# Transformer decoder stack with linear, block and window attention, PEER and FFN

A Trainium2 kernel in raw Bass, and a series of changes to it. Each change is traced through the code, then its result is given.

Each engine has a hand-written program over shared SBUF buffers and eight PSUM banks. PE work is cut into numbered jobs: the last PE instruction of job `j` raises `pe_done`, the Vector engine waits for `j + 1` (for `tap2_done` in the `up` jobs), empties bank `j % 8` and raises `evac_done`, and the PE reuses a bank only after `evac_done` reaches `j - 7`. The SP queue loads weights into slots of `W`, while the Pool queue gathers PEER rows for 16 units into `ubuf` and `vbuf` behind `idx_ready`, `dots_done` and `rows_summed`. Each FFN layer runs 11 passes over the two halves `UP[0]` and `UP[1]`, with convolution taps, Silu and a Pool product filling `HT`. A per-layer-embedding step follows, which transposes `PIN` into `PINT`, forms a gate and multiplies it with the `proj` matmuls.

## The inputs

The reference program's inputs, by name, type and shape:

~~~text
x: float32 [1, 256, 1024]
norm1_w: float32 [1, 1024]
w_in: float32 [1, 1024, 3088]
gla_w_alpha: float32 [1, 16, 256]
gla_b_alpha: float32 [1, 256]
gla_out_norm_w: float32 [1, 128]
moba_q_norm_w: float32 [1, 64]
moba_k_norm_w: float32 [1, 64]
mix_scale: float32 [1, 1024]
w_out: float32 [1, 1024, 1024]
norm2_w: float32 [1, 1024]
peer_w_query: float32 [1, 1024, 2048]
peer_subkeys: float32 [1, 8, 2, 128, 128]
peer_u: float32 [1, 16384, 1024]
peer_v: float32 [1, 16384, 1024]
p_2: float32 [2, 1, 256, 256]
mix_norm_2: float32 [2, 1024]
ab_w_in_2: float32 [1, 1024, 3584]
hg_lb_logits_2: float32 [1, 512]
hg_out_norm_2: float32 [1, 128]
ab_w_out_2: float32 [1, 1024, 1024]
c_w_in_2: float32 [1, 1024, 1536]
q_norm_2: float32 [1, 64]
k_norm_2: float32 [1, 64]
sinks_2: float32 [1, 16]
rel_bias_2: float32 [32, 16]
c_w_out_2: float32 [1, 1024, 1024]
ffn_norm_2: float32 [2, 1024]
ffn_up_2: float32 [2, 1024, 5632]
ffn_conv_2: float32 [2, 3, 5632]
ffn_conv_b_2: float32 [2, 5632]
ffn_down_2: float32 [2, 2816, 1024]
ple_norm_2: float32 [2, 1024]
ple_gate_2: float32 [2, 1024, 1024]
ple_proj_2: float32 [2, 256, 1024]
~~~

## The kernel

This version passes the check below. Parts that the changes do not touch are left out, as marked.

~~~python
from contextlib import ExitStack
import numpy as np
import concourse.bass as bass
from concourse import mybir
F32 = mybir.dt.float32
U32 = mybir.dt.uint32
ALU = mybir.AluOpType
ACT = mybir.ActivationFunctionType
AX = mybir.AxisListType.X
P = 128
D = 1024
S = 256
TT = S // P
KC = D // P
EPS = 1e-6
NEG = -1e30
GH, GDK, GDV, GRANK, CH = 4, 64, 128, 16, 64
MH, HD = 8, 64
PH, NKEYS, TOPK = 8, 128, 16
UNITS = TT * PH
SWH, SWKV, WIN, NBUCK = 16, 4, 128, 32
DFF = 2816
FT = DFF // P
PLE = 256
LEVELS = [1, 2, 4, 8, 16, 32]
BANK = 512
PLAN = [("vecs", 1), ("conv", 1), ("relb", 1), ("norm0", 4), ("win", 12), ("gr", 1),
# ... lines 28 to 40 left out
J, N = {}, {}
# ... lines 42 to 45 left out
END = {k: J[k] + N[k] for k in J}
def shape_constants():
# ... lines 48 to 51 left out
    def put(name, a):
        at[name] = (sum(c.shape[1] for c in cols), a.shape[1])
        cols.append(a.astype(np.float32))
# ... lines 55 to 70 left out
    put("iota", np.tile(np.arange(TOPK), (P, 1)))
# ... lines 72 to 84 left out
    outside = np.tile(np.where(band, 0.0, NEG), (SWH, 1)).astype(np.float32)
    return small, at, levels, onehot, outside
def build(nc, a, out, at):
    ctx = ExitStack()
    with ctx:
        sems = {}
        def sem(name):
            if name not in sems:
                sems[name] = ctx.enter_context(nc.semaphore(name))
            return sems[name]
        def sb(name, shape, dt=F32):
            return ctx.enter_context(nc.sbuf_tensor(name, shape, dt))
        SLOT = 4096
        W = sb("weights", [P, 7 * SLOT])
        X = sb("x_res", [P, TT, D])
        XN = sb("x_norm", [P, TT, D])
        XNT = sb("x_normT", [P, KC, S])
        PROJ = sb("proj", [P, 7168])
        A = sb("work_a", [P, 4096])
        B = sb("work_b", [P, 4096])
        C = sb("consts", [P, sum(n for _, n in at.values())])
        VEC = sb("vec_cols", [P, 72])
        CONV = sb("conv_cols", [P, 2, 4 * 2 * FT])
        GAIN = sb("gain_rows", [P, 2 * GDV + 4 * HD])
        ALB = sb("alpha_bias", [P, GH * GDK])
        SINK = sb("sink_rows", [P, SWH])
        SS = sb("stats", [P, 96])
        SCR = W[:, 6 * SLOT:7 * SLOT]
        PS = ctx.enter_context(nc.psum_tensor("ps", [P, 8, BANK], F32))
        def const(name):
            o, n = at[name]
            return C[:, o:o + n]
# ... lines 117 to 121 left out
        NORM_COL = {0: 0, 1: None, 2: 8, 3: 24, 4: 40, 5: 16, 6: 32, 7: 48}
        MIX_COL = {0: 56, 1: None, 2: None}
        LB_GAIN, HG_GAIN = GAIN[:, 0:GDV], GAIN[:, GDV:2 * GDV]
        QK_GAIN = [GAIN[:, 2 * GDV + n * HD:2 * GDV + (n + 1) * HD] for n in range(4)]
# ... lines 126 to 128 left out
        BIAS = PROJ[:, 3072:7168].rearrange("p (h s) -> p h s", h=SWH)
        HT = PROJ[:, 0:FT * S].rearrange("p (c t) -> p c t", c=FT)
        flatT = XNT[:, :, :].rearrange("p c t -> p (c t)")
        KZ = flatT.rearrange("p (t v n) -> p t v n", t=TT, v=8)
        KZT = B[:, 0:2048].rearrange("p (v t) -> p v t", v=8)
        QT = B[:, 2048:4096].rearrange("p (v t) -> p v t", v=8)
        PB = A[:, 0:2048]
        PT = A[:, 2048:4096].rearrange("p (b t) -> p b t", t=P)
        ST = SCR[:, 0:1536].rearrange("p (c h v) -> p c h v", c=3, h=4)
        KSC = SCR[:, 1536:3072].rearrange("p (c n) -> p c n", c=3)
        LEV = SCR[:, 3328:4096].rearrange("p (l t) -> p l t", l=6)
        DEC = SS[:, 40:56]
        UTW = B[:, 0:16]
        W_GR = B[:, 3072:3072 + KC * GRANK].rearrange("p (c n) -> p c n", c=KC)
        W_ALPHA = B[0:GRANK, 3328:3584]
        GRT = B[0:GRANK, 3584:3840]
# ... lines 145 to 149 left out
        AT = B[:, 2048:3072].rearrange("p (t h n) -> p t h n", t=TT, h=4)
        gDECR = A[:, 2560:2568]
        OUTN = A[:, 0:1024].rearrange("p (t n) -> p t n", t=TT)
        SQ = A[:, 1024:2048].rearrange("p (t n) -> p t n", t=TT)
        OH = B[0:NBUCK, 0:384]
        RB = B[0:NBUCK, 384:400]
        OUTSIDE = B[0:SWH, 400:784]
        BROW = B[0:SWH, 784:1168]
        VROW = B[0:72, 1200:1328]
        CROW = [B[0:2 * 2 * FT, 1328 + P * n:1328 + P * (n + 1)] for n in range(4)]
        qT = A[:, :].rearrange("p (u t) -> p u t", u=16)
        SKN = B[:, 2048:4096].rearrange("p (u n) -> p u n", u=16)
        SKT = B[:, 0:2048].rearrange("p (u n) -> p u n", u=16)
        SCORE = PROJ[:, 0:4096]
        N2W = PROJ[:, 4096:5120]
        DIAG = PROJ[:, 5120:6144].rearrange("p (q k n) -> p q k n", q=2, k=4)
        R = PROJ[:, 6144:7168]
# ... lines 167 to 179 left out
        RI = sb("route_idx", [P, 96], U32)
# ... lines 181 to 185 left out
        NU, NV = 8, 16
# ... lines 187 to 197 left out
        UP = [SCR[:, n * 2048:(n + 1) * 2048].rearrange("p (c g n) -> p c g n", c=KC, g=2) for n in range(2)]
        WD = W[:, 0:FT * D].rearrange("p (c n) -> p c n", c=FT)
        CT = A[:, 0:1024].rearrange("p (q n) -> p q n", q=2)
        GATE = A[:, 2048:4096].rearrange("p (t n) -> p t n", t=TT)
        PIN = B[:, 0:1024].rearrange("p (l t n) -> p l t n", l=2, t=TT)
        PINT = B[:, 1024:1536].rearrange("p (c t) -> p c t", c=2)
        PTMP = B[:, 2048:2560]
        PER = 3 * P - 1
        bias_scratch = nc.dram_tensor("bias_scratch", (SWH, P * PER), F32, kind="Internal").ap()
# ... lines 207 to 211 left out
        def cols512(m, c0, n=512):
            return m[:, c0:c0 + n].rearrange("(c p) n -> p c n", p=P)
# ... lines 214 to 217 left out
        CHUNKS = []
# ... lines 219 to 229 left out
        LOAD_NO, SLOT_OF = {}, {}
# ... lines 231 to 236 left out
        def _(sp):
            def chunk(name, n, after=None):
                if after is not None:
                    sp.wait_ge(pe_done, after)
                s = SLOT_OF[name, n]
                src = [c for c in CHUNKS if c[0] == name and c[1] == n][0][3]
                dst = slot[s][:, 0:src.shape[1] * src.shape[2]].rearrange("p (c n) -> p c n", c=src.shape[1])
                sp.dma_start(dst, src).then_inc(w_loaded[s], 16)
# ... lines 245 to 255 left out
                sp.dma_start(CROW[2 * l + 1][0:2 * FT, :], taps[4 * FT:6 * FT, :]).then_inc(sem("conv_loaded"), 16)
                sp.dma_start(CROW[2 * l + 1][2 * FT:4 * FT, :],
                             a["ffn_conv_b_2"][l:l + 1, :].rearrange("k (c p) -> (k c) p", p=P)).then_inc(sem("conv_loaded"), 16)
            sp.dma_start(OH, a["c_onehot"]).then_inc(sem("rel_loaded"), 16)
            sp.dma_start(RB, a["rel_bias_2"]).then_inc(sem("rel_loaded"), 16)
            sp.dma_start(OUTSIDE, a["c_outside"]).then_inc(sem("rel_loaded"), 16)
            chunk("win", 1)
            sp.dma_start(W_GR, cols512(w_in, 1536, GRANK)).then_inc(sem("gr_loaded"), 16)
            sp.dma_start(W_ALPHA, a["gla_w_alpha"][0]).then_inc(sem("gr_loaded"), 16)
            for dst, src in ((LB_GAIN, a["gla_out_norm_w"]), (HG_GAIN, a["hg_out_norm_2"]), (QK_GAIN[0], a["moba_q_norm_w"]),
                             (QK_GAIN[1], a["moba_k_norm_w"]), (QK_GAIN[2], a["q_norm_2"]), (QK_GAIN[3], a["k_norm_2"]),
                             (ALB[:, :], a["gla_b_alpha"]), (SINK[:, :], a["sinks_2"])):
                sp.dma_start(dst, src[0].partition_broadcast(P)).then_inc(sem("gain_loaded"), 16)
            sp.dma_start(SCR[:, 3328:4096], a["c_levels"]).then_inc(sem("levels_loaded"), 16)
            for n in range(2, 6):
                chunk("win", n)
            sp.wait_ge(sem("bias_row"), 1)
            sp.dma_start(bias_scratch.rearrange("h (t u) -> h t u", u=PER),
                         BROW[:, 0:PER].unsqueeze(1).broadcast_to([SWH, P, PER])).then_inc(sem("bias_written"), 16)
            for n in range(2):
                chunk("wout", n, after=J["win"] + 2 * (n + 1))
            for n in range(4):
                chunk("query", n, after=J["win"] + 2 * (n + 3))
            sp.wait_ge(evac_done, END["mb_O1"])
            sp.dma_start(N2W, a["norm2_w"][0].partition_broadcast(P)).then_inc(sem("n2w_loaded"), 16)
            sp.dma_start(SKN, a["peer_subkeys"][0].rearrange("h q k d -> k (h q) d")).then_inc(sem("subkeys_loaded"), 16)
            sp.wait_ge(sem("dots_done"), 4 * UNITS)
            for n in range(6):
                chunk("ab", n, after=END["peer"])
            chunk("ab", 6, after=J["ab"] + 2)
            for n in range(2):
                chunk("about", n, after=J["ab"] + 2 * (n + 2))
            def ffn_loads(l, ready):
                def up_pair(i, first=False):
                    for q in range(2):
                        if not first:
                            sp.wait_ge(pe_done, i * 2 + (J[f"up{l}"] + q - 1))
                        src = up_w[l].rearrange("(c p) (g n) -> p c g n", p=P, g=2)
                        for g in range(2):
                            sp.dma_start(UP[q][:, :, g, :], src[:, :, g, bass.ds(i * (2 * P) + q * P, P)]).then_inc(up_loaded[q], 16)
                def down_pair(i):
                    sp.dma_start(W[:, bass.ds(i * 2048, 2048)].rearrange("p (c n) -> p c n", c=2),
                                 down_w[l, bass.ds(i * (2 * P), 2 * P), :].rearrange("(c p) n -> p c n", p=P)
                                 ).then_inc(sem("down_loaded"), 16)
                sp.wait_ge(evac_done, ready)
                up_pair(0, first=True)
                sp.wait_ge(pe_done, END["about" if l == 0 else "cout"])
                down_pair(0)
                with sp.Fori(1, FT // 2) as i:
                    up_pair(i)
                    down_pair(i)
            def ple_loads(l):
                for n in range(2):
                    sp.wait_ge(sem("down_rows"), 3 * l + n + 1)
                    chunk(f"gate{l}", n)
                sp.wait_ge(sem("down_rows"), 3 * l + 3)
                chunk(f"proj{l}", 0)
            ffn_loads(0, END["hg_O"])
            sp.dma_start(PIN[:, 0], a["p_2"][0, 0].rearrange("(t p) n -> p t n", p=P)).then_inc(sem("p_loaded"), 16)
            ple_loads(0)
            for n in range(3):
                chunk("c", n, after=END["down0"])
            sp.wait_ge(sem("bias_written"), 16)
            sp.dma_start(BIAS, bass.AP(bias_scratch.tensor, P - 1, [[PER - 1, P], [P * PER, SWH], [1, 2 * P]])
                         ).then_inc(sem("bias_loaded"), 16)
            for n in range(2):
                chunk("cout", n, after=J["gate0"] + 2 * (n + 1))
            ffn_loads(1, END["up0"])
            sp.dma_start(PIN[:, 1], a["p_2"][1, 0].rearrange("(t p) n -> p t n", p=P)).then_inc(sem("p_loaded"), 16)
            ple_loads(1)
            for t in range(TT):
                sp.wait_ge(sem("x_final"), t + 1)
                sp.dma_start(out[0, t * P:(t + 1) * P, :], X[:, t, :]).then_inc(sem("out_written"), 16)
            sp.wait_ge(sem("out_written"), 16 * TT)
        @block.gpsimd
        def _(pool):
            pool.wait_ge(pe_done, END["query"])
            def unit(u, q, first=False):
                def hold(s, value):
                    pool.wait_ge(sem(s), value)
                    if not isinstance(value, int):
                        pool.sem_inc(sem("gather_holds"))
                hold("idx_ready", u + 1)
                for b in range(4):
                    if not (first and b < 2):
                        hold("dots_done", u * 4 + (b - 1))
                    for k in range(4):
                        n = (4 * b + k) % NU
                        nc.gpsimd.indirect_dma_start(
                            out=ubuf[n], out_offset=None, in_=a["peer_u"][0],
                            in_offset=bass.IndirectOffsetOnAxis(ap=r_idx[:, q, 4 * b + k:4 * b + k + 1], axis=0)
                        ).then_inc(u_loaded[n], 16)
                    if not first:
                        hold("rows_summed", u * 4 + (b - 3))
                    for k in range(4):
                        n = 4 * b + k
                        nc.gpsimd.indirect_dma_start(
                            out=vbuf[n], out_offset=None, in_=a["peer_v"][0],
                            in_offset=bass.IndirectOffsetOnAxis(ap=r_idx[:, q, n:n + 1], axis=0)
                        ).then_inc(v_loaded[n], 16)
            unit(0, 0, first=True)
            unit(1, 1)
            with pool.Fori(1, UNITS // 2) as i:
                unit(i * 2, 0)
                unit(i * 2 + 1, 1)
            for l in range(2):
                with pool.Fori(0, FT // 2) as i:
                    for q in range(2):
                        pool.wait_ge(sem("silu_done"), i * 2 + (FT * l + q + 1))
                        nc.gpsimd.tensor_tensor(PROJ[:, bass.ds(i * (2 * S) + q * S, S)], CT[:, q, 0:S], CT[:, q, S:2 * S],
                                                ALU.mult).then_inc(sem("hidden_ready"), 1)
        @block.scalar
        def _(act):
            own = [0]
            def link(ins):
                own[0] += 1
                ins.then_inc(sem("act_chain"), 1)
                act.wait_ge(sem("act_chain"), own[0])
            root_no, rstd = [0], sem("root_done")
            def root(dst, src, n):
                root_no[0] += 1
                act.wait_ge(sem("sumsq_ready"), root_no[0])
                nc.scalar.activation(dst, src, ACT.Sqrt, bias=eps_col, scale=1.0 / n).then_inc(rstd, 1)
# ... lines 379 to 389 left out
            nc.scalar.activation(DEC[:, 0:8], gDECR, ACT.Exp).then_inc(sem("g_exp"), 1)
            act.wait_ge(evac_done, END["win"])
            nc.scalar.activation(proj_in[:, :, 1024:1536], proj_in[:, :, 1024:1536], ACT.Silu).then_inc(sem("silu_gate"), 1)
            root(SS[:, 16:24], SS[:, 8:16], GDV)
            root(SS[:, 56:88], SS[:, 8:40], HD)
            att_no = [0]
            def exp_unit(cols, sink=False):
                att_no[0] += 1
                act.wait_ge(sem("att_sub"), att_no[0])
                nc.scalar.activation(PB[:, 0:cols], PB[:, 0:cols], ACT.Exp).then_inc(sem("att_exp"), 1)
                if sink:
                    nc.scalar.activation(SS[:, 16:24], SS[:, 16:24], ACT.Exp).then_inc(sem("sink_exp"), 1)
# ... lines 402 to 404 left out
            def gate_exp(u):
                act.wait_ge(sem("top_ready"), u + 1)
                nc.scalar.activation(r_e, r_e, ACT.Exp).then_inc(sem("gate_exp"), 1)
            def gelu(u, b):
                act.wait_ge(sem("dots_done"), u * 4 + (b + 1))
                nc.scalar.activation(r_act[:, b % 2], r_dot[:, b % 2], ACT.Gelu).then_inc(sem("gelu_done"), 1)
            def diag(u, b, wait=True):
                act.wait_ge(sem("weights_ready"), u * 4 + (b + 1))
                if wait:
                    act.wait_ge(sem("rows_summed"), u * 4 + (b - 1))
                for k in range(4):
                    ins = nc.scalar.activation(DIAG[:, b % 2, k, :], ident, ACT.Copy, scale=r_wt[:, b % 2, k:k + 1])
                ins.then_inc(sem("diag_ready"), 1)
            def act_unit(u, first=False, last=False):
                for b in range(4):
                    gelu(u, b)
                    if b > 0:
                        diag(u, b - 1, wait=not (first and b <= 2))
                    elif not first:
                        diag(u - 1, 3)
                    if b == 1 and not last:
                        gate_exp(u + 1)
# ... lines 427 to 460 left out
            def act_ffn(l):
                j0 = J[f"up{l}"]
                with act.Fori(0, FT // 2) as i:
# ... lines 464 to 470 left out
                    for q in range(2):
                        act.wait_ge(evac_done, i * 2 + (j0 + q + 1))
                        nc.scalar.activation(CT[:, q, 0:S], CT[:, q, 0:S], ACT.Silu).then_inc(sem("silu_done"), 1)
                    act.wait_ge(sem("hidden_ready"), i * 2 + (FT * l + 2))
            def CT2(q, g, n):
                return CT[:, q, g * S:g * S + n]
            def act_ple(l):
                root(SS[:, 2:4], SS[:, 0:2], D)
                act.wait_ge(evac_done, END[f"gate{l}"])
                nc.scalar.activation(GATE, GATE, ACT.Sigmoid).then_inc(sem("ple_sigmoid"), 1)
            root(SS[:, 2:4], SS[:, 0:2], D)
# ... lines 482 to 491 left out
        def _(v):
            own, counts = [0], {}
            def step(ins, s=None, wait=True):
                s = s or "dve_chain"
                counts[s] = counts.get(s, 0) + 1
                ins.then_inc(sem(s), 1)
                if wait:
                    v.wait_ge(sem(s), counts[s])
            def bank(j):
                v.wait_ge(pe_done, j + 1)
                return PS[:, j % 8, :]
            def freed(ins, j, wait=False):
                ins.then_inc(evac_done, 1)
                if wait:
                    v.wait_ge(evac_done, j + 1)
            def bc(ap, n, axis=2):
                x = ap.unsqueeze(axis)
                shape = list(x.shape)
                shape[axis] = n
                return x.broadcast_to(shape)
            norm_no = [0]
            def reciprocal_root(dst, src):
                norm_no[0] += 1
                v.wait_ge(sem("root_done"), norm_no[0])
                step(nc.vector.reciprocal(dst, src))
            def transposed(j, n, dst, col=None):
                for m in range(n):
                    src = bank(j + m)[:, :].rearrange("p (c t) -> p c t", c=2)
                    d = dst[:, 2 * m:2 * m + 2, :]
                    if col is None:
                        freed(nc.vector.tensor_copy(d, src), j + m)
                    else:
                        freed(nc.vector.tensor_tensor(d, src, bc(VEC[:, col + 2 * m:col + 2 * m + 2], S), ALU.mult), j + m)
                v.wait_ge(evac_done, j + n)
            def norm(k, gain=None):
                for t in range(TT):
# ... lines 528 to 538 left out
            def evac_cols(j, n, dst, w=BANK):
                for m in range(n):
                    for t in range(TT):
                        freed(nc.vector.tensor_copy(dst[:, t, m * w:(m + 1) * w], bank(j + 2 * m + t)), j + 2 * m + t)
                v.wait_ge(evac_done, j + 2 * n)
            def add_residual(j, n):
                for m in range(n):
                    for t in range(TT):
                        d = X[:, t, m * BANK:(m + 1) * BANK]
                        freed(nc.vector.tensor_tensor(d, bank(j + 2 * m + t), d, ALU.add), j + 2 * m + t)
                v.wait_ge(evac_done, j + 2 * n)
            step(nc.vector.memset(SS[:, 95:96], EPS), "eps_ready")
            v.wait_ge(sem("const_loaded"), 16)
# ... lines 552 to 554 left out
            v.wait_ge(sem("rel_loaded"), 48)
            freed(nc.vector.tensor_tensor(BROW, bank(J["relb"])[0:SWH, 0:384], OUTSIDE, ALU.add), J["relb"], wait=True)
            step(nc.vector.tensor_copy(SS[0:1, 6:7], SS[0:1, 95:96]), "bias_row")
            v.wait_ge(sem("x_loaded"), 16)
# ... lines 559 to 563 left out
            freed(nc.vector.tensor_tensor(g2, bank(J["alpha"]).rearrange("p (t n) -> p t n", t=TT),
                                          bc(ALB[:, :], TT, 1), ALU.add), J["alpha"], wait=True)
            step(nc.vector.scalar_tensor_tensor(out=gE, in0=gG, scalar=-1.0, in1=gG, op0=ALU.mult, op1=ALU.max), "g_abs")
            v.wait_ge(sem("g_log"), 1)
# ... lines 568 to 590 left out
            def recurrence(kst, width, dec4, first_job, rows):
                for c in range(3):
                    step(nc.vector.tensor_scalar(KSC[:, c, 0:width], kst[:, c // 2], const("chunk_rows")[:, c % 2:c % 2 + 1], None,
                                                 ALU.mult), "kst_ready", wait=False)
                for c in range(3):
                    j = first_job + c
# ... lines 597 to 606 left out
            def head_norm(first_job, gain, gates, dst):
                for t in range(TT):
                    freed(nc.vector.tensor_copy(OUTN[:, t], bank(first_job + t)), first_job + t)
                v.wait_ge(evac_done, first_job + TT)
                step(nc.vector.tensor_tensor(SQ, OUTN, OUTN, ALU.mult))
                o4, q4 = (x.rearrange("p t (h n) -> p (t h) n", n=GDV) for x in (OUTN, SQ))
                step(nc.vector.tensor_reduce(SS[:, 8:16], q4, AX, ALU.add), "sumsq_ready")
                reciprocal_root(SS[:, 16:24], SS[:, 16:24])
                step(nc.vector.tensor_tensor(o4, o4, bc(SS[:, 16:24], GDV), ALU.mult))
                step(nc.vector.tensor_tensor(o4, o4, bc(gain, 8, 1), ALU.mult))
                step(nc.vector.tensor_tensor(dst, OUTN, gates, ALU.mult))
            v.wait_ge(sem("g_exp"), 4)
            KTMP = A[:, 3072:3584].rearrange("p (h n) -> p h n", h=4)
            gdec = DEC[:, 0:8].rearrange("p (j c) -> p j c", j=2)
            def gla_dec4(c):
                x = gdec[:, :, c].unsqueeze(2).unsqueeze(3).broadcast_to([P, 2, 2, GDV])
                return x.rearrange("p j h n -> p (j h) n") if False else x
            st_tmp = KTMP.rearrange("p (j h) n -> p j h n", j=2)
            def recurrence_gla():
                for c in range(3):
                    step(nc.vector.tensor_scalar(KSC[:, c, 0:256], gKST[:, c // 2], const("chunk_rows")[:, c % 2:c % 2 + 1], None,
                                                 ALU.mult), "kst_ready", wait=False)
                for c in range(3):
                    j = J["gla_U"] + c
# ... lines 631 to 642 left out
            def head_rms(view, n, ss, rs):
                sq = PSQ(n)
                step(nc.vector.tensor_tensor(sq, view, view, ALU.mult))
                for t in range(TT):
                    step(nc.vector.tensor_reduce(ss[:, t * n:(t + 1) * n], sq[:, t], AX, ALU.add),
                         "sumsq_ready" if t == TT - 1 else None)
                reciprocal_root(rs, rs)
            def PSQ(n):
                return A[:, 0:TT * n * HD].rearrange("p (t h n) -> p t h n", t=TT, n=HD)
            def softmax_unit(j0, tag, t, heads, add, dst, sink=None):
                nk = 1 if t == 0 else 2
                cols = nk * P
# ... lines 655 to 674 left out
                for m in range(2 * nk):
                    j = j0["P"] + m
                    freed(nc.vector.tensor_copy(PT[:, 4 * m:4 * m + 4, :], bank(j).rearrange("p (b t) -> p b t", b=4)), j)
                v.wait_ge(evac_done, j0["P"] + 2 * nk)
                src = bank(j0["O"]).rearrange("p (h n) -> p h n", h=8)
                freed(nc.vector.tensor_tensor(dst.rearrange("p (h n) -> p h n", h=8), src, bc(den, HD), ALU.mult), j0["O"], True)
            def copy_keys(view, heads):
                for par in range(2):
                    src = view.rearrange("p t (j h) n -> p t j h n", h=2)[:, :, :, par, :]
                    dst = KZ.rearrange("p t (j h) n -> p t j h n", h=2)[:, :, :, par, par * HD:(par + 1) * HD]
                    step(nc.vector.tensor_copy(dst, src), "keys_ready")
# ... lines 686 to 693 left out
            for t in range(TT):
# ... lines 695 to 697 left out
                tmp = [A[:, n * 512:(n + 1) * 512].rearrange("p (h n) -> p h n", h=16) for n in range(4)]
                step(nc.vector.tensor_tensor(tmp[0], x1, cos, ALU.mult), wait=False)
                step(nc.vector.tensor_tensor(tmp[1], x2, sin, ALU.mult), wait=False)
                step(nc.vector.tensor_tensor(tmp[2], x2, cos, ALU.mult), wait=False)
                step(nc.vector.tensor_tensor(tmp[3], x1, sin, ALU.mult))
                step(nc.vector.tensor_tensor(x1, tmp[0], tmp[1], ALU.subtract), wait=False)
                step(nc.vector.tensor_tensor(x2, tmp[2], tmp[3], ALU.add))
            step(nc.vector.memset(flatT, 0.0))
# ... lines 706 to 708 left out
            def causal(h0, n, cols):
                return bc(causal_add[:, 2 * P - cols:2 * P], n, 1)
# ... lines 711 to 724 left out
            def routed(u, q):
                n = [0]
                v.sem_clear(sem("route_step"))
                def then(ins):
                    n[0] += 1
                    ins.then_inc(sem("route_step"), 1)
                    v.wait_ge(sem("route_step"), n[0])
                def top16(vals, best, index, width):
                    then(nc.vector.max(best[:, 0:8], vals))
                    then(nc.vector.max_index(index[:, 0:8], best[:, 0:8], vals))
                    then(nc.vector.match_replace(r_w[:, 0:width], best[:, 0:8], vals, NEG))
                    then(nc.vector.max(best[:, 8:16], r_w[:, 0:width]))
                    then(nc.vector.max_index(index[:, 8:16], best[:, 8:16], r_w[:, 0:width]))
# ... lines 738 to 752 left out
                nc.vector.scalar_tensor_tensor(out=r_idx[:, q], in0=r_i[:, 0], scalar=float(NKEYS), in1=r_i[:, 1],
                                               op0=ALU.mult, op1=ALU.add).then_inc(sem("idx_ready"), 1)
                then(nc.vector.memset(SS[:, 6:7], 0.0))
                nc.vector.memset(SS[:, 7:8], 0.0).then_inc(sem("top_ready"), 1)
# ... lines 757 to 760 left out
            def dots(u, q, t, b):
                for k in range(4):
                    n = (4 * b + k) % NU
                    v.wait_ge(u_loaded[n], u * 32 + 16 * (1 + b // 2))
                    ins = nc.vector.tensor_tensor_reduce(out=ubuf[n], in0=ubuf[n], in1=XN[:, t], scale=1.0, scalar=0.0,
                                                         op0=ALU.mult, op1=ALU.add, accum_out=r_dot[:, b % 2, k:k + 1])
                ins.then_inc(sem("dots_done"), 1)
            def weights(u, q, b):
                v.wait_ge(sem("gelu_done"), u * 4 + (b + 1))
                nc.vector.tensor_tensor(r_wt[:, b % 2], r_act[:, b % 2], r_gate[:, q, 4 * b:4 * b + 4],
                                        ALU.mult).then_inc(sem("weights_ready"), 1)
            def vec_unit(u, q, t, first=False, last=False):
                for b in range(4):
                    if not (first and b < 2):
# ... lines 775 to 798 left out
            for t in range(TT):
                for m in range(2):
                    j = J["peer"] + 2 * t + m
                    d = X[:, t, m * BANK:(m + 1) * BANK]
                    freed(nc.vector.tensor_tensor(d, bank(j), d, ALU.add), j)
            v.wait_ge(evac_done, END["peer"])
            norm(2)
            evac_cols(J["ab"], 7, proj_ab)
# ... lines 807 to 868 left out
            for c in range(3):
                step(nc.vector.tensor_scalar(KSC[:, c], hKST[:, c // 2], const("chunk_rows")[:, c % 2:c % 2 + 1], None,
                                             ALU.mult), "kst_ready", wait=False)
            for c in range(3):
                j = J["hg_U"] + c
                freed(nc.vector.tensor_copy(ST[:, c], bank(j).rearrange("p (h n) -> p h n", h=4)), j, True)
                if c:
                    for h in range(4):
                        step(nc.vector.scalar_tensor_tensor(out=ST[:, c, h], in0=ST[:, c - 1, h],
                                                            scalar=hdec[:, h, c, CH - 1:CH], in1=ST[:, c, h],
                                                            op0=ALU.mult, op1=ALU.add), wait=(h == 3))
            step(nc.vector.memset(SS[:, 6:7], 0.0), "state_ready")
            v.wait_ge(sem("h_silu"), 2)
# ... lines 882 to 885 left out
            def vec_ffn(l, k):
                norm(k)
                j0 = J[f"up{l}"]
                with v.Fori(0, FT // 2) as i:
                    for q in range(2):
                        v.wait_ge(sem("tap2_done"), i * 2 + (FT * l + q + 1))
                        for tap in (1, 0):
# ... lines 893 to 895 left out
                            for g in range(2):
                                d = CT[:, q, g * S + n:(g + 1) * S]
                                ins = nc.vector.scalar_tensor_tensor(
                                    out=d, in0=PS[:, (j0 + q) % 8, g * S:(g + 1) * S - n],
                                    scalar=CONV[:, l, bass.ds(i * 2 + (tap * 2 * FT + g * FT + q), 1)], in1=d,
                                    op0=ALU.mult, op1=ALU.add)
                            ins.then_inc(sem("tap1_done") if tap else evac_done, 1)
                for t in range(TT):
                    for m in range(2):
                        j = J[f"down{l}"] + 2 * t + m
                        d = X[:, t, m * BANK:(m + 1) * BANK]
                        freed(nc.vector.tensor_tensor(d, bank(j), d, ALU.add), j)
                v.wait_ge(evac_done, END[f"down{l}"])
            def vec_ple(l, k):
                norm(k)
                transposed(J[f"pT{l}"], 1, PINT)
                evac_cols(J[f"gate{l}"], 2, GATE)
                v.wait_ge(sem("ple_sigmoid"), l + 1)
                for t in range(TT):
                    for m in range(2):
                        j = J[f"proj{l}"] + 2 * t + m
                        g = GATE[:, t, m * BANK:(m + 1) * BANK]
                        freed(nc.vector.tensor_tensor(g, bank(j), g, ALU.mult), j, True)
                        d = X[:, t, m * BANK:(m + 1) * BANK]
                        step(nc.vector.tensor_tensor(d, d, g, ALU.add), "x_final" if l == 1 and m == 1 else None)
# ... lines 921 to 940 left out
                def biased(h0, n, cols, base=8 * hg_):
                    return BIAS[:, base + h0:base + h0 + n, 2 * P - cols:2 * P]
# ... lines 943 to 950 left out
        def _(pe):
            def bank(j):
                if j >= 8:
                    pe.wait_ge(evac_done, j - 7)
                return PS[:, j % 8, :]
            def transposes(j, blocks):
                b = bank(j)
                for n, src in enumerate(blocks):
                    ins = pe.transpose(b[:, n * P:(n + 1) * P], src, ident)
                ins.then_inc(pe_done, 1)
            def norm_T(j, src=None):
                s = src if src is not None else XN
                for m in range(4):
                    transposes(j + m, [s[:, t, (2 * m + c) * P:(2 * m + c + 1) * P] for c in range(2) for t in range(TT)])
            xn_no = [0]
            def norm(k):
                xn_no[0] += TT
                pe.wait_ge(sem("xn_ready"), xn_no[0])
                norm_T(J[f"norm{k}"])
            def loaded(name, n):
                pe.wait_ge(w_loaded[SLOT_OF[name, n]], LOAD_NO[name, n])
            def dense(name, chunks, ready):
                pe.wait_ge(evac_done, ready)
                for n in range(chunks):
                    loaded(name, n)
                    for t in range(TT):
                        b = bank(J[name] + 2 * n + t)
                        for c in range(KC):
                            ins = pe.matmul(b, XNT[:, c, t * P:(t + 1) * P], wk[SLOT_OF[name, n]][:, c, :],
                                            start=(c == 0), stop=(c == KC - 1))
                        ins.then_inc(pe_done, 1)
# ... lines 982 to 996 left out
            ins.then_inc(pe_done, 1)
            pe.wait_ge(evac_done, END["gr"])
            b = bank(J["alpha"])
            for t in range(TT):
# ... lines 1001 to 1017 left out
            transposes(J["gla_T"] + 2, [proj_in[:, t, j * P:(j + 1) * P] for j in range(2) for t in range(TT)])
            pe.wait_ge(evac_done, END["gla_T"])
            for t in range(TT):
                b = bank(J["gla_A"] + t)
# ... lines 1022 to 1048 left out
            def qk_T(j, nq, qsrc, first_keys):
                pe.wait_ge(sem("keys_ready"), first_keys)
                for m in range(nq // 2):
                    transposes(j + m, [qsrc(t, 2 * m + c) for c in range(2) for t in range(TT)])
                for m in range(4):
                    transposes(j + nq // 2 + m, [KZ[:, t, 2 * m + c, :] for c in range(2) for t in range(TT)])
                pe.wait_ge(evac_done, j + nq // 2 + 4)
            def softmax_unit(j0, t, no, pair, variant, values):
                nk = 1 if t == 0 else 2
# ... lines 1058 to 1067 left out
                for m in range(2 * nk):
                    transposes(j0["P"] + m, [PB[:, (4 * m + n) * P:(4 * m + n + 1) * P] for n in range(4)])
                pe.wait_ge(evac_done, j0["P"] + 2 * nk)
                b = bank(j0["O"])
                for h in range(8):
# ... lines 1073 to 1085 left out
            for m in range(4):
                transposes(J["subk"] + m, [SKN[:, 4 * m + n, :] for n in range(4)])
            pe.wait_ge(evac_done, END["norm1"])
            for m in range(8):
                n = m // 2
# ... lines 1091 to 1098 left out
                ins.then_inc(pe_done, 1)
            pe.wait_ge(evac_done, END["query"])
            for m in range(8):
                t, h0 = m // 4, (m % 4) * 2
# ... lines 1103 to 1107 left out
            def sum_rows(u, t):
                for b in range(4):
                    pe.wait_ge(sem("diag_ready"), u * 4 + (b + 1))
                    for k in range(4):
                        n = 4 * b + k
                        pe.wait_ge(v_loaded[n], u * 16 + 16)
                        for m in range(2):
                            ins = pe.matmul(PS[:, (J["peer"] + 2 * t + m) % 8, :], DIAG[:, b % 2, k, :],
                                            vbuf[n][:, m * BANK:(m + 1) * BANK], start=False, stop=False, skip_group_check=True)
                    ins.then_inc(sem("rows_summed"), 1)
            for t in range(TT):
# ... lines 1119 to 1124 left out
                for acc in accs:
                    pe.matmul(acc[:, 0:P], zeros, ident, start=False, stop=True, skip_group_check=True).then_inc(pe_done, 1)
            norm(2)
            dense("ab", 7, END["norm2"])
# ... lines 1129 to 1142 left out
            for m in range(4):
                b = bank(J["sb_C"] + m)
                pe.matmul(b, incl, B[:, m * BANK:(m + 1) * BANK], start=True, stop=False, skip_group_check=True)
                pe.matmul(b.rearrange("p (h t) -> p h t", h=2)[:, :, P:S], ones, L1[:, 2 * m:2 * m + 2, :],
                          start=False, stop=True, skip_group_check=True).then_inc(pe_done, 1)
            for m in range(2):
                b = bank(J["sb_C"] + 4 + m)
# ... lines 1150 to 1174 left out
            for m in range(2):
                transposes(J["hg_T"] + 2 + m, [hKK[:, t, (2 * m + c) * P:(2 * m + c + 1) * P] for c in range(2) for t in range(TT)])
            pe.wait_ge(evac_done, END["hg_T"])
            for t in range(TT):
                b = bank(J["hg_D"] + t)
# ... lines 1180 to 1183 left out
            for n in range(len(LEVELS)):
                pe.wait_ge(sem("h_lev"), 2 * n + 2)
                e = hE0 if n % 2 == 0 else hE1
                for t in range(TT):
                    b = bank(J["hg_L"] + 2 * n + t)
# ... lines 1189 to 1198 left out
            norm_T(J["mix1"])
            dense("about", 2, END["mix1"])
            def ffn(l, k):
                norm(k)
                pe.wait_ge(evac_done, END[f"norm{k}"])
                j0 = J[f"up{l}"]
                with pe.Fori(0, FT // 2) as i:
                    for q in range(2):
                        pe.wait_ge(up_loaded[q], i * 32 + (32 * (FT // 2) * l + 32))
                        pe.wait_ge(evac_done, i * 2 + (j0 + q - 1))
                        for g in range(2):
                            for c in range(KC):
                                ins = pe.matmul(PS[:, (j0 + q) % 8, g * S:(g + 1) * S], UP[q][:, c, g, :], XNT[:, c, :],
                                                start=(c == 0), stop=(c == KC - 1))
                        ins.then_inc(pe_done, 1)
                pe.wait_ge(evac_done, END[f"up{l}"])
                pe.wait_ge(sem("down_loaded"), 16 * (FT // 2) * (l + 1))
                pe.wait_ge(sem("hidden_ready"), FT * (l + 1))
                j1 = J[f"down{l}"]
                for c in range(FT):
                    for t in range(TT):
                        for m in range(2):
                            ins = pe.matmul(PS[:, (j1 + 2 * t + m) % 8, :], HT[:, c, t * P:(t + 1) * P],
                                            WD[:, c, m * BANK:(m + 1) * BANK], start=(c == 0), stop=(c == FT - 1))
                            if c == FT - 1:
                                ins.then_inc(pe_done, 1)
                    if c in (3, 7, 11):
                        ins.then_inc(sem("down_rows"), 1)
            def ple(l, k):
                norm(k)
                pe.wait_ge(sem("p_loaded"), 16 + 16 * l)
                transposes(J[f"pT{l}"], [PIN[:, l, t, c * P:(c + 1) * P] for c in range(2) for t in range(TT)])
                dense(f"gate{l}", 2, END[f"norm{k}"])
                loaded(f"proj{l}", 0)
                pe.wait_ge(evac_done, END[f"pT{l}"])
                wp = slot[SLOT_OF[f"proj{l}", 0]][:, 0:2 * D].rearrange("p (c n) -> p c n", c=2)
                for t in range(TT):
                    for m in range(2):
                        b = bank(J[f"proj{l}"] + 2 * t + m)
                        for c in range(2):
                            ins = pe.matmul(b, PINT[:, c, t * P:(t + 1) * P], wp[:, c, m * BANK:(m + 1) * BANK],
                                            start=(c == 0), stop=(c == 1))
                        ins.then_inc(pe_done, 1)
            ffn(0, 3)
            ple(0, 4)
            norm(5)
            dense("c", 3, END["norm5"])
            qk_T(J["sw_T"], 8, lambda t, j: proj_c[:, t, j * P:(j + 1) * P], 6)
            for u in range(4):
                t, g = u // 2, u % 2
                softmax_unit({k: J[f"sw_{k}{u}"] for k in "LPO"}, t, 3 + u,
                             lambda h, g=g: (8 * g + h) // 2, lambda h, g=g: ((8 * g + h) // 4) * 2 + h % 2,
                             lambda k, h, g=g: proj_c[:, k, 1280 + ((8 * g + h) // 4) * HD:1280 + ((8 * g + h) // 4 + 1) * HD])
            pe.wait_ge(sem("mixed"), 3)
            norm_T(J["mix2"])
            dense("cout", 2, END["mix2"])
            ffn(1, 6)
            ple(1, 7)
_INS = ['x', 'norm1_w', 'w_in', 'gla_w_alpha', 'gla_b_alpha', 'gla_out_norm_w', 'moba_q_norm_w', 'moba_k_norm_w',
        'mix_scale', 'w_out', 'norm2_w', 'peer_w_query', 'peer_subkeys', 'peer_u', 'peer_v', 'p_2', 'mix_norm_2',
        'ab_w_in_2', 'hg_out_norm_2', 'ab_w_out_2', 'c_w_in_2', 'q_norm_2', 'k_norm_2', 'sinks_2',
        'rel_bias_2', 'c_w_out_2', 'ffn_norm_2', 'ffn_up_2', 'ffn_conv_2', 'ffn_conv_b_2', 'ffn_down_2',
        'ple_norm_2', 'ple_gate_2', 'ple_proj_2']
def kernel(**inputs):
    import numpy as _np
    import concourse.bacc as _bacc
    from concourse.bass_utils import run_bass_kernel_spmd as _run
    nc = _bacc.Bacc("TRN2", target_bir_lowering=False, num_devices=1)
    small, at, levels, onehot, outside = shape_constants()
    arrays, aps = {}, {}
    given = [(n, _np.ascontiguousarray(inputs[n])) for n in _INS]
    given += [("c_small", small), ("c_levels", levels), ("c_onehot", onehot), ("c_outside", outside)]
    for name, arr in given:
        arrays[f"in_{name}"] = arr
        aps[name] = nc.dram_tensor(f"in_{name}", arr.shape, mybir.dt.from_np(arr.dtype), kind="ExternalInput").ap()
    out = nc.dram_tensor("out_0", (1, S, D), F32, kind="ExternalOutput").ap()
# ... lines 1275 to 1278 left out
~~~

## The check

Each version is built for the chip and then run in the instruction-level simulator with its race detector on. The run must end, and the outputs must be finite and agree with the reference within bounds. A version can fail by a data race (a PSUM bank conflict among them), a semaphore race, a deadlock, NaN or inf, wrong values, a read of memory that it has not written, or a refusal by the build. The simulator fills memory that was never written with NaN and refuses most reads of bytes that still belong to an earlier tile.

## Change 1, to the kernel above

~~~diff
--- before.py
+++ after.py
@@ -298,7 +298,7 @@
                                  down_w[l, bass.ds(i * (2 * P), 2 * P), :].rearrange("(c p) n -> p c n", p=P)
                                  ).then_inc(sem("down_loaded"), 16)
                 sp.wait_ge(evac_done, ready)
-                up_pair(0, first=True)
+                up_pair(0)
                 sp.wait_ge(pe_done, END["about" if l == 0 else "cout"])
                 down_pair(0)
                 with sp.Fori(1, FT // 2) as i:
@@ -332,9 +332,9 @@
             pool.wait_ge(pe_done, END["query"])
             def unit(u, q, first=False):
                 def hold(s, value):
+                    value = value if isinstance(value, int) else pool.snap(value)
+                    pool.wait_ge(sem("idx_ready"), 1)
                     pool.wait_ge(sem(s), value)
-                    if not isinstance(value, int):
-                        pool.sem_inc(sem("gather_holds"))
                 hold("idx_ready", u + 1)
                 for b in range(4):
                     if not (first and b < 2):
~~~

The first `up_pair(0)` of each layer now waits on `pe_done`, and `hold` on the Pool queue snaps loop-dependent values and waits on `idx_ready` instead of incrementing `gather_holds`. Two things are to be checked: whether `pe_done` can reach the values awaited in `up_pair(0)` without the weights it loads, and whether the snapped values in `unit` fit the Pool engine's registers.

With `i` equal to 0, the wait in `up_pair` asks `pe_done` for `J[f"up{l}"] - 1` ahead of `UP[0]` and `J[f"up{l}"]` ahead of `UP[1]`. In `ffn` the PE calls `norm(k)` first, and `norm_T` issues four jobs with one `pe_done` increment each. Its first wait on `up_loaded[q]` stands after them. Before `ffn` the PE ran `dense("about", 2, END["mix1"])` or `dense("cout", 2, END["mix2"])`, whose chunks SP issues before it calls `ffn_loads`. Both awaited counts are therefore reached with no byte of `UP` loaded, and no circle forms.

The units outside `pool.Fori` pass integers, which are not snapped. Inside it each `unit` calls `hold` 1 + 4 + 4 = 9 times, so one pass snaps 18 values. Each value is used only by `pool.wait_ge(sem(s), value)` two lines on, and `_bacc.Bacc` allocates registers. One snapped value is live at a time beside the loop's own, so they fit. The added `idx_ready` wait asks for 1, which unit 0 already awaits, and every gather keeps its own count.

Verdict: it passes the check.

Result: the version passed the check.

## Change 2, on top of change 1

~~~diff
--- before.py
+++ after.py
@@ -286,10 +286,8 @@
             for n in range(2):
                 chunk("about", n, after=J["ab"] + 2 * (n + 2))
             def ffn_loads(l, ready):
-                def up_pair(i, first=False):
+                def up_pair(i):
                     for q in range(2):
-                        if not first:
-                            sp.wait_ge(pe_done, i * 2 + (J[f"up{l}"] + q - 1))
                         src = up_w[l].rearrange("(c p) (g n) -> p c g n", p=P, g=2)
                         for g in range(2):
                             sp.dma_start(UP[q][:, :, g, :], src[:, :, g, bass.ds(i * (2 * P) + q * P, P)]).then_inc(up_loaded[q], 16)
@@ -302,6 +300,7 @@
                 sp.wait_ge(pe_done, END["about" if l == 0 else "cout"])
                 down_pair(0)
                 with sp.Fori(1, FT // 2) as i:
+                    sp.wait_ge(pe_done, i * 2 + J[f"up{l}"])
                     up_pair(i)
                     down_pair(i)
             def ple_loads(l):
@@ -330,11 +329,13 @@
         @block.gpsimd
         def _(pool):
             pool.wait_ge(pe_done, END["query"])
+            idle = pool.alloc_register("idle")
+            pool.reg_mov(idle, 0)
             def unit(u, q, first=False):
                 def hold(s, value):
-                    value = value if isinstance(value, int) else pool.snap(value)
-                    pool.wait_ge(sem("idx_ready"), 1)
                     pool.wait_ge(sem(s), value)
+                    if not isinstance(value, int):
+                        pool.reg_alu(idle, idle, 0, ALU.add)
                 hold("idx_ready", u + 1)
                 for b in range(4):
                     if not (first and b < 2):
@@ -1230,7 +1231,6 @@
                 transposes(J[f"pT{l}"], [PIN[:, l, t, c * P:(c + 1) * P] for c in range(2) for t in range(TT)])
                 dense(f"gate{l}", 2, END[f"norm{k}"])
                 loaded(f"proj{l}", 0)
-                pe.wait_ge(evac_done, END[f"pT{l}"])
                 wp = slot[SLOT_OF[f"proj{l}", 0]][:, 0:2 * D].rearrange("p (c n) -> p c n", c=2)
                 for t in range(TT):
                     for m in range(2):
~~~

The waits inside `up_pair` become one `pe_done` wait per loop pass, `hold` uses an `idle` register operation instead of `snap`, and `ple` drops its wait for `END[f"pT{l}"]`. Two things are to be checked: whether the loop's wait covers the PE's last reads of both `UP` halves, and whether `PINT` is written before the `proj` matmuls read it.

In pass `i` the SP loop runs `sp.wait_ge(pe_done, i * 2 + J[f"up{l}"])` before either half is loaded. Pass `i - 1` read `UP[0]` in job `J[f"up{l}"] + 2i - 2` and `UP[1]` in the next one. Finishing that later job takes `pe_done` to `J[f"up{l}"] + 2i`, which is the awaited value. Both halves are free when the DMAs are issued.

In `ple` the PE issues four norm jobs, one `pT` job, four `gate` jobs and four `proj` jobs. Let T be `J[f"pT{l}"]`; then `END[f"norm{k}"]` is T and `proj` starts at T + 5. On the Vector engine `transposed(J[f"pT{l}"], 1, PINT)` copies bank T into `PINT` and raises `evac_done` to T + 1.

Ahead of the first `proj` matmul the PE has waited for T in `dense(f"gate{l}", 2, END[f"norm{k}"])`, for T - 2 in `bank`, and for weights in `loaded(f"proj{l}", 0)`. A count of T is reached before the copy, so the matmul's read of `PINT` in `B` is unordered with the write.

Verdict: it fails with a data race.

Result: the version failed with a data race.

~~~text
RaceCondition: Single-core race (core 0)
READ(work_b) without proper synchronization with prior op WRITE(work_b) which is DVE instruction #1512, but this READ is only synchronized with DVE instructions through #1511.
Prior Instruction I-3114 : DVE TensorCopy wait:S[pe_done]>=198 out=[dt.float32@work_b_set+1024:[[4096, 128], [1, 512]]] in=[dt.float32@ps_set+2560:[[4096, 128], [1, 512]]]  update:S[evac_done]++1
Current Instruction I-5169 :  PE Matmult wait:S[evac_done]>=195 out=[dt.float32@ps_set+1024:[[4096, 128], [1, 512]]] in=[dt.float32@weights_set+8192:[[28672, 128], [1, 512]], dt.float32@work_b_set+1024:[[4096, 128], [1, 128]]] start_tensor_calc=True stop_tensor_calc=False tile_size=(128, 128) tile_position=(0, 0) 
~~~

## Change 3, to the kernel above

~~~diff
--- before.py
+++ after.py
@@ -286,10 +286,8 @@
             for n in range(2):
                 chunk("about", n, after=J["ab"] + 2 * (n + 2))
             def ffn_loads(l, ready):
-                def up_pair(i, first=False):
+                def up_pair(i):
                     for q in range(2):
-                        if not first:
-                            sp.wait_ge(pe_done, i * 2 + (J[f"up{l}"] + q - 1))
                         src = up_w[l].rearrange("(c p) (g n) -> p c g n", p=P, g=2)
                         for g in range(2):
                             sp.dma_start(UP[q][:, :, g, :], src[:, :, g, bass.ds(i * (2 * P) + q * P, P)]).then_inc(up_loaded[q], 16)
@@ -298,10 +296,11 @@
                                  down_w[l, bass.ds(i * (2 * P), 2 * P), :].rearrange("(c p) n -> p c n", p=P)
                                  ).then_inc(sem("down_loaded"), 16)
                 sp.wait_ge(evac_done, ready)
-                up_pair(0, first=True)
+                up_pair(0)
                 sp.wait_ge(pe_done, END["about" if l == 0 else "cout"])
                 down_pair(0)
                 with sp.Fori(1, FT // 2) as i:
+                    sp.wait_ge(pe_done, i * 2 + J[f"up{l}"])
                     up_pair(i)
                     down_pair(i)
             def ple_loads(l):
@@ -330,11 +329,13 @@
         @block.gpsimd
         def _(pool):
             pool.wait_ge(pe_done, END["query"])
+            idle = pool.alloc_register("idle")
+            pool.reg_mov(idle, 0)
             def unit(u, q, first=False):
                 def hold(s, value):
                     pool.wait_ge(sem(s), value)
                     if not isinstance(value, int):
-                        pool.sem_inc(sem("gather_holds"))
+                        pool.reg_alu(idle, idle, 0, ALU.add)
                 hold("idx_ready", u + 1)
                 for b in range(4):
                     if not (first and b < 2):
~~~

The per-half waits in `up_pair` become one `pe_done` wait at the head of the SP loop, and `hold` adds zero to an `idle` register instead of incrementing `gather_holds`. Two things are to be checked: whether that wait covers the PE's last reads of both `UP` halves, and whether each loop-time `hold` still blocks the gathers behind it until its semaphore reaches its value.

Job `J[f"up{l}"] + 2(i - 1) + q` reads `UP[q]` for pass `i - 1`, and its last matmul raises `pe_done` to `J[f"up{l}"] + 2i + q - 1`. For `q` equal to 1 that is `J[f"up{l}"] + 2i`, exactly the value at the loop head, and `UP[0]` is released one count sooner. To get there the PE needs `up_loaded[0]` and `up_loaded[1]` no further than pass `i - 1`: two DMAs of 16 make 32 per half and pass, and SP issued them before this wait. One wait covers both halves and can always be met.

In `hold`, `pool.wait_ge(sem(s), value)` comes first and `pool.reg_alu(idle, idle, 0, ALU.add)` second; the gathers of the block come after both on the Pool queue. `idle` starts at 0 through `pool.reg_mov(idle, 0)`, so the addition leaves 0 and touches no semaphore. The Trainium skill's page "DMA: Bandwidth & Descriptors" puts a semaphore wait on the issuing sequencer, before dispatch. No gather is dispatched until `idx_ready`, `dots_done` or `rows_summed` has its value, so each `hold` still blocks.

Verdict: it passes the check.

Result: the version passed the check.

## Change 4, on top of change 3

~~~diff
--- before.py
+++ after.py
@@ -300,7 +300,6 @@
                 sp.wait_ge(pe_done, END["about" if l == 0 else "cout"])
                 down_pair(0)
                 with sp.Fori(1, FT // 2) as i:
-                    sp.wait_ge(pe_done, i * 2 + J[f"up{l}"])
                     up_pair(i)
                     down_pair(i)
             def ple_loads(l):
@@ -329,13 +328,11 @@
         @block.gpsimd
         def _(pool):
             pool.wait_ge(pe_done, END["query"])
-            idle = pool.alloc_register("idle")
-            pool.reg_mov(idle, 0)
             def unit(u, q, first=False):
                 def hold(s, value):
                     pool.wait_ge(sem(s), value)
                     if not isinstance(value, int):
-                        pool.reg_alu(idle, idle, 0, ALU.add)
+                        pool.sem_inc(sem("gather_holds"))
                 hold("idx_ready", u + 1)
                 for b in range(4):
                     if not (first and b < 2):
~~~

The `pe_done` wait at the head of the SP loop in `ffn_loads` is removed, and `hold` increments `gather_holds` again instead of updating the `idle` register. Two things are to be checked: whether the PE has finished reading `UP[q]` before the next pair's DMAs overwrite it, and whether each loop-time `hold` still blocks the gathers into `ubuf` and `vbuf` behind it.

`up_pair(0)` issues two DMAs into each half, `UP[0]` and `UP[1]`, each adding 16 to `up_loaded[q]`. SP then waits only for `END["about" if l == 0 else "cout"]` on `pe_done`, a count the PE reaches before the norm jobs and any `up` job. `down_pair(0)` has no wait, and pass 1 starts straight with `up_pair(i)`, which writes the same columns of `W` again.

Between the two writes of `UP[0]` no SP line awaits `up_loaded[0]` or a finished `up` job. The Trainium skill's page "DMA: Bandwidth & Descriptors" says that a later DMA on the same queue is not ordered behind an earlier one's writes. The pass 1 write therefore races the pass 0 write, and this is met before any clash with the PE. The PE's reads are unguarded too: `UP[0]` is free only at `J[f"up{l}"] + 1`, which nothing on SP awaits.

In `hold` the wait still precedes the gathers, and `pool.sem_inc(sem("gather_holds"))` leaves `dots_done` and `rows_summed` alone, so that place holds. The `UP` loads overwrite each other unordered.

Verdict: it fails with a data race.

Result: the version failed with a data race.

~~~text
RaceCondition: Single-core race (core 0)
WRITE(weights) without proper synchronization with prior op WRITE(weights) that updates up_loaded0 to 16, but this WRITE only waited on up_loaded0 >= 0. Both are SDMA packets (numbered per (queue, engine) ring, over the whole run, in the order their producers registered them): prior is packets on HWDGE queue of SP (qSPDynamicHW) engines 0,1,2,3,4,5,6,7,8,9,10,11,12,13,14,15 (#50 on engine 0); current is packets on HWDGE queue of SP (qSPDynamicHW) engines 0,1,2,3,4,5,6,7,8,9,10,11,12,13,14,15 (#55 on engine 0): same ring (engine 0), but no packet from #50 up to (not including) #55 carries DMB o [cut]
[cut]
~~~

## Change 5, on top of change 3

~~~diff
--- before.py
+++ after.py
@@ -329,13 +329,11 @@
         @block.gpsimd
         def _(pool):
             pool.wait_ge(pe_done, END["query"])
-            idle = pool.alloc_register("idle")
-            pool.reg_mov(idle, 0)
             def unit(u, q, first=False):
                 def hold(s, value):
                     pool.wait_ge(sem(s), value)
                     if not isinstance(value, int):
-                        pool.reg_alu(idle, idle, 0, ALU.add)
+                        pool.sem_inc(sem("gather_holds"))
                 hold("idx_ready", u + 1)
                 for b in range(4):
                     if not (first and b < 2):
@@ -1231,7 +1229,6 @@
                 transposes(J[f"pT{l}"], [PIN[:, l, t, c * P:(c + 1) * P] for c in range(2) for t in range(TT)])
                 dense(f"gate{l}", 2, END[f"norm{k}"])
                 loaded(f"proj{l}", 0)
-                pe.wait_ge(evac_done, END[f"pT{l}"])
                 wp = slot[SLOT_OF[f"proj{l}", 0]][:, 0:2 * D].rearrange("p (c n) -> p c n", c=2)
                 for t in range(TT):
                     for m in range(2):
~~~

In `hold` the `idle` register operation gives way to an increment of `gather_holds`, and `ple` drops its wait on `evac_done` for `END[f"pT{l}"]`. Two things are to be checked: whether each loop-time `hold` still blocks the gathers behind it until its semaphore reaches its value, and whether another wait orders the copy into `PINT` before the `proj` matmuls read it.

Each loop-time `hold` runs `pool.wait_ge(sem(s), value)` and then `pool.sem_inc(sem("gather_holds"))`. The gathers into `ubuf` follow a `dots_done` wait for `u * 4 + (b - 1)`, those into `vbuf` a `rows_summed` wait for `u * 4 + (b - 3)`. The increment goes to a third semaphore, so neither count is moved and the gathers stay behind their waits.

Let T be `J[f"pT{l}"]`. The PE's jobs run from four norm jobs, ending at T, through `pT` at T and `gate` at T + 1 to T + 4, up to `proj` at T + 5 to T + 8. The Vector engine's copy of bank T into `PINT` is the step that lifts `evac_done` from T to T + 1.

The remaining PE waits on `evac_done` are `END[f"norm{k}"]`, which is T, and `pe.wait_ge(evac_done, j - 7)`, which asks T - 2 for job T + 5. `loaded(f"proj{l}", 0)` concerns weights. Only job T + 8 asks for T + 1, after three `proj` jobs have read `PINT`. The first `proj` matmul can read `PINT` before the copy writes it.

Verdict: it fails with a data race.

Result: the version failed with a data race.

~~~text
RaceCondition: Single-core race (core 0)
READ(work_b) without proper synchronization with prior op WRITE(work_b) which is DVE instruction #1512, but this READ is only synchronized with DVE instructions through #1511.
Prior Instruction I-3113 : DVE TensorCopy wait:S[pe_done]>=198 out=[dt.float32@work_b_set+1024:[[4096, 128], [1, 512]]] in=[dt.float32@ps_set+2560:[[4096, 128], [1, 512]]]  update:S[evac_done]++1
Current Instruction I-5168 :  PE Matmult wait:S[evac_done]>=195 out=[dt.float32@ps_set+1024:[[4096, 128], [1, 512]]] in=[dt.float32@weights_set+8192:[[28672, 128], [1, 512]], dt.float32@work_b_set+1024:[[4096, 128], [1, 128]]] start_tensor_calc=True stop_tensor_calc=False tile_size=(128, 128) tile_position=(0, 0) 
~~~

## Change 6, on top of change 3

This one passes the check and is taken as given; later changes start from it.

~~~diff
--- before.py
+++ after.py
@@ -329,13 +329,11 @@
         @block.gpsimd
         def _(pool):
             pool.wait_ge(pe_done, END["query"])
-            idle = pool.alloc_register("idle")
-            pool.reg_mov(idle, 0)
             def unit(u, q, first=False):
                 def hold(s, value):
                     pool.wait_ge(sem(s), value)
                     if not isinstance(value, int):
-                        pool.reg_alu(idle, idle, 0, ALU.add)
+                        pool.sem_inc(sem("gather_holds"))
                 hold("idx_ready", u + 1)
                 for b in range(4):
                     if not (first and b < 2):
~~~

## Change 7, on top of change 6

~~~diff
--- before.py
+++ after.py
@@ -331,9 +331,9 @@
             pool.wait_ge(pe_done, END["query"])
             def unit(u, q, first=False):
                 def hold(s, value):
+                    value = value if isinstance(value, int) else pool.snap(value)
+                    pool.wait_ge(sem("idx_ready"), 1)
                     pool.wait_ge(sem(s), value)
-                    if not isinstance(value, int):
-                        pool.sem_inc(sem("gather_holds"))
                 hold("idx_ready", u + 1)
                 for b in range(4):
                     if not (first and b < 2):
@@ -1229,7 +1229,6 @@
                 transposes(J[f"pT{l}"], [PIN[:, l, t, c * P:(c + 1) * P] for c in range(2) for t in range(TT)])
                 dense(f"gate{l}", 2, END[f"norm{k}"])
                 loaded(f"proj{l}", 0)
-                pe.wait_ge(evac_done, END[f"pT{l}"])
                 wp = slot[SLOT_OF[f"proj{l}", 0]][:, 0:2 * D].rearrange("p (c n) -> p c n", c=2)
                 for t in range(TT):
                     for m in range(2):
~~~

In `hold`, loop-dependent values are now snapped and a wait on `idx_ready` replaces the `gather_holds` increment, while `ple` drops its wait on `evac_done` for `END[f"pT{l}"]`. Two things are to be checked: whether the evacuation into `PINT` is complete before the `proj` matmuls read it, and whether the snapped values in `unit` fit the Pool engine's registers.

`transposed(J[f"pT{l}"], 1, PINT)` on the Vector engine waits for the `pT` job, copies its bank into `PINT` and raises `evac_done`. With T for `J[f"pT{l}"]`, that copy takes the count to T + 1. The PE's four norm jobs end at T, `gate` takes T + 1 to T + 4, and `proj` begins at T + 5.

Before its first `proj` matmul the PE passes `dense(f"gate{l}", 2, END[f"norm{k}"])`, which waits for T, the bank waits of `gate`, which ask at most T - 3, and the bank wait of job T + 5, which asks T - 2. `loaded(f"proj{l}", 0)` awaits a weight DMA. All can be satisfied while `PINT` is still unwritten, so the matmul's read of `PINT[:, c, t * P:(t + 1) * P]` races the copy.

In `unit` a loop pass makes 18 snaps, nine per unit. Each value dies at `pool.wait_ge(sem(s), value)`, and `_bacc.Bacc` allocates registers, so one is live at a time and they fit. The registers hold; the read of `PINT` has no order against its write.

Verdict: it fails with a data race.

Result: the version failed with a data race.

~~~text
RaceCondition: Single-core race (core 0)
READ(work_b) without proper synchronization with prior op WRITE(work_b) which is DVE instruction #1512, but this READ is only synchronized with DVE instructions through #1511.
Prior Instruction I-3125 : DVE TensorCopy wait:S[pe_done]>=198 out=[dt.float32@work_b_set+1024:[[4096, 128], [1, 512]]] in=[dt.float32@ps_set+2560:[[4096, 128], [1, 512]]]  update:S[evac_done]++1
Current Instruction I-5180 :  PE Matmult wait:S[evac_done]>=195 out=[dt.float32@ps_set+1024:[[4096, 128], [1, 512]]] in=[dt.float32@weights_set+8192:[[28672, 128], [1, 512]], dt.float32@work_b_set+1024:[[4096, 128], [1, 128]]] start_tensor_calc=True stop_tensor_calc=False tile_size=(128, 128) tile_position=(0, 0) 
~~~
